# A change to a kernel

A Trainium2 kernel in raw Bass. Each change is traced through the code before it is run; then its result is given, and at the end why.

## The inputs

From the reference program:

~~~python
D_MODEL = 2048
BATCH = 1
SEQ = 256
DEPTH = 1
N_META = 16
D_FF = 5632
FFN_RES = 0.5
EPS = 1e-6
DSA_HEADS = 8
DSA_HEAD_DIM = 128
DSA_WIDTH = DSA_HEADS * DSA_HEAD_DIM
IDX_HEADS = 16
IDX_DIM = 64
TOPK_MAX = 256
Q_BLOCK = 128
GLA_HEADS = 4
GLA_DK = 128
GLA_DV = 256
GLA_KEY_WIDTH = GLA_HEADS * GLA_DK
GLA_WIDTH = GLA_HEADS * GLA_DV
GLA_GATE_RANK = 16
GLA_TAU = 16.0
GLA_CHUNK = 64
MIX_WIDTH = DSA_WIDTH + GLA_WIDTH
IN_SPLITS = (DSA_WIDTH, DSA_WIDTH, DSA_WIDTH,
             IDX_HEADS * IDX_DIM, IDX_DIM, IDX_HEADS,
             GLA_KEY_WIDTH, GLA_KEY_WIDTH, GLA_WIDTH,
             GLA_GATE_RANK, GLA_WIDTH)
IN_WIDTH = sum(IN_SPLITS)
CHUNK = 64
D_RWKV = D_MODEL // 2
D_HGRN = D_MODEL - D_RWKV
RWKV_HEAD = 64
RWKV_HEADS = D_RWKV // RWKV_HEAD
DECAY_RANK = max(32, int(round(1.8 * D_RWKV ** 0.5 / 32)) * 32)
A_RANK = max(32, int(round(1.8 * D_RWKV ** 0.5 / 32)) * 32)
VRES_RANK = max(32, int(round(1.3 * D_RWKV ** 0.5 / 32)) * 32)
def setup_inputs(seed=0):
    out = dict(first_inputs(seed))
    for name, value in second_inputs(seed + 1).items():
        if name != "x":
            out[name + "_2"] = value
    return out
def setup_inputs(seed=0):
    import zlib
    import numpy as np
    out = dict(_drawn_inputs(seed))
    spreads = {}
    factors = {'b_gate': 8.0,
     'gla_norm_g': 3.945,
     'mix_post_g': 3.616,
     'ffn2_pre_g': 5.612,
     'ffn2_post_g': 8.0,
     'w_decay_up_2': 8.0,
     'a0_2': 6.233,
     'k_k_2': 200.0,
     'k_a_2': 5.042,
     'ln_x_w_2': 54.256,
     'ln_x_b_2': 200.0,
     'g_norm_w_2': 40.088,
     'ln_b_2': 2.809}
    for name, (base, spread) in spreads.items():
        noise = np.random.default_rng([zlib.crc32(name.encode()), seed]).standard_normal(out[name].shape)
        drawn = base * np.exp(spread * noise) if base else spread * noise
        out[name] = __import__('jax').numpy.asarray(drawn.astype(out[name].dtype))
    for name, factor in factors.items():
        out[name] = (out[name] * factor).astype(out[name].dtype)
    return out
~~~

## The kernel

This version passes the check below. Parts that the changes do not touch are left out, as marked.

~~~python
from contextlib import ExitStack
import concourse.bass as bass
from concourse import mybir
import numpy as np
ALU = mybir.AluOpType
ACT = mybir.ActivationFunctionType
AX = mybir.AxisListType
F32 = mybir.dt.float32
F32R = mybir.dt.float32r
U8 = mybir.dt.uint8
P = 128
D = 2048
DC = D // P
N_META = 16
SEQ = 256
T1 = N_META + SEQ
D_FF = 5632
FT = D_FF // P
# ... lines 19 to 21 left out
IDX_HEADS = 16
# ... lines 23 to 33 left out
        self.sem = ctx.enter_context(nc.semaphore(name))
        self.n = 0
    def on(self, instruction, by=1):
        instruction.then_inc(self.sem, by)
        self.n += by
        return instruction
class Machine:
    def __init__(self, nc, ctx):
        self.nc, self.ctx = nc, ctx
        self.signals = {}
        self.unit = 0
        self.group = 0
        self.pairs = 0
        self.squares = 0
    def sb(self, name, shape, dt=F32, ctx=None, side="left"):
        return (ctx or self.ctx).enter_context(self.nc.sbuf_tensor(name, shape, dt, side=side))
    def sig(self, name):
        if name not in self.signals:
            self.signals[name] = Signal(self.nc, self.ctx, name)
        return self.signals[name]
    def open_x(self, name):
        self.x_scope = self.ctx.enter_context(ExitStack())
        self.x_hi, self.x_lo = (self.sb(f"{name}_{part}", [P, DC, T1], F32R, self.x_scope, "right") for part in ("hi", "lo"))
# ... lines 57 to 61 left out
    def block(self):
        return self.nc.Block(no_gpsimd_drain=True)
# ... lines 64 to 73 left out
        self.base = {s: s.n for s in (self.summed, self.scaled, self.rooted)}
# ... lines 75 to 84 left out
        cleared = self.m.sig("acc_cleared")
# ... lines 86 to 113 left out
        self.m, self.h, self.T, self.gain, self.update, self.norm = m, h, T, gain, update, norm
        self.scaled, self.added = m.sig("update_scaled"), m.sig("residual_added")
        self.high, self.low = m.sig("x_high"), m.sig("x_low")
        self.base = {s: s.n for s in (self.scaled, self.added, self.high, self.low)}
    def dve(self, dve, middle):
        base = self.base
# ... lines 120 to 198 left out
        bank, start, stop = stage.bank(u)
# ... lines 200 to 220 left out
    first = 1 if feed is not None else 0
    last = max(count // 4 - 1, first)
# ... lines 223 to 235 left out
        def _(sp):
            over(sp, lambda i, u: ring.load(sp, i, u))
# ... lines 238 to 293 left out
    per_group, pairs, chunks = 1, 0, DC
# ... lines 295 to 304 left out
    def bank(self, u):
        return 0, True, True
    def tile(self, i, u):
        return self.out[:, bass.ds(4 * i + u, 1), 0:self.T].rearrange("p a t -> p (a t)")
# ... lines 309 to 344 left out
    per_group, pairs, norm, norm_rstd = 2, FT // 2, None, None
# ... lines 346 to 352 left out
        first = self.half * (FT // 2) * P
# ... lines 354 to 356 left out
    def bank(self, u):
        return u % 2, True, True
# ... lines 359 to 367 left out
        group, pair = self.g0 + u // 2, self.p0 + u // 2
# ... lines 369 to 392 left out
class Down:
    per_group, pairs = 2, 0
# ... lines 395 to 402 left out
        first = (self.half * 2 + u % 2) * self.chunks * P
# ... lines 404 to 408 left out
    def bank(self, u):
        return 0, u % 2 == 0, u % 2 == 1
    def tile(self, i, u):
        return self.y[:, bass.ds(2 * i + u // 2, 1), 0:self.T].rearrange("p a t -> p (a t)")
    def evacuate_act(self, act, i, u):
        m, group = self.m, self.g0 + u // 2
        if u % 2 == 1 and self.half == 0:
            act.wait_ge(m.units_done, self.n0 + 4 * i + u + 1 + SPLIT)
            act.activation(self.tile(i, u), m.dense_bank(group, 0)[:, 0:self.T], ACT.Copy).then_inc(m.banks_free, 1)
    def evacuate_dve(self, dve, i, u):
        m, group = self.m, self.g0 + u // 2
        if u % 2 == 1 and self.half == 1:
            dve.wait_ge(m.units_done, self.n0 + 4 * i + u + 1 + SPLIT)
            dve.tensor_tensor(self.tile(i, u), m.dense_bank(group, 0)[:, 0:self.T], self.tile(i, u),
                              ALU.add).then_inc(m.banks_free, 1)
# ... lines 424 to 430 left out
FREE_BANKS = [0, 1, 4, 5, 2, 6]
OUT_BANKS = [4, 5, 2, 6, 0, 1]
LEVELS = [64, 32, 16, 8, 4, 2, 1]
def make_masks(m, pool):
    made, full = m.sig("masks_made"), m.masks_full
    made.on(pool.memset(full[:, :, :], 0.0))
    pool.wait_ge(made.sem, made.n)
    for level, h in enumerate(LEVELS):
        view = full[:, level, :].rearrange("p (n a h) -> p n a h", a=2, h=h)[:, :, 1, :]
        made.on(pool.memset(view, 1.0))
        blocks = P // (2 * h)
        for base, sign in ((0, 1), (h - 1, -1)):
# ... lines 443 to 450 left out
def to_tokens(m, source, chunks, tiles, tokens, name):
    turned = m.sig("chunks_turned")
    bank = FREE_BANKS
    copied = [m.sig("turned_copied_act"), m.sig("turned_copied_dve")]
    groups = [(j, c) for j in range(len(tiles)) for c in range(0, chunks, 4)]
    turned0, copied0 = turned.n, [c.n for c in copied]
    with m.block() as block:
        @block.tensor
        def _(pe):
            for g, (j, c0) in enumerate(groups):
                t0, n = tiles[j]
                if g >= 4:
                    pe.wait_ge(copied[g % 2].sem, copied0[g % 2] + (g - 4) // 2 + 1)
# ... lines 464 to 467 left out
        def copy(eng, parity):
            for g, (j, c0) in enumerate(groups):
                if g % 2 == parity:
                    n = tiles[j][1]
                    dst, src = tokens[0:n, j, c0 * P:(c0 + 4) * P], m.ps[0:n, bank[g % 4], :]
                    eng.wait_ge(turned.sem, turned0 + g + 1)
# ... lines 474 to 476 left out
        def _(act):
            copy(act, 0)
        @block.vector
        def _(dve):
            copy(dve, 1)
def index_scores(m, proj, scores, scope):
# ... lines 483 to 485 left out
    keys, turned, scaled = m.sig("idx_keys_copied"), m.sig("idx_weights_turned"), m.sig("idx_weights_scaled")
    made, relued, added = m.sig("idx_logits_made"), m.sig("idx_relued"), m.sig("idx_added")
    masked = m.sig("idx_masked")
    with m.block() as block:
        @block.scalar
        def _(act):
            keys.on(act.activation(ik2[0:IDX_DIM, :], proj[0:IDX_DIM, 32, :], ACT.Copy))
            keys.on(act.activation(ik2[IDX_DIM:P, :], proj[0:IDX_DIM, 32, :], ACT.Copy))
        @block.tensor
        def _(pe):
            w = proj[IDX_DIM:IDX_DIM + IDX_HEADS, 32, :]
            for j, (t0, n) in enumerate(QUERIES):
                mm = pe.matmul(m.ps[0:n, 2, j * 32:j * 32 + IDX_HEADS], w[:, t0:t0 + n],
                               m.ident[IDX_DIM:IDX_DIM + IDX_HEADS, IDX_DIM:IDX_DIM + IDX_HEADS],
                               start=True, stop=True)
            turned.on(mm)
        @block.vector
        def _(dve):
            dve.wait_ge(turned.sem, turned.n)
            for j, (t0, n) in enumerate(QUERIES):
                scaled.on(dve.tensor_scalar(weights[0:n, j, :], m.ps[0:n, 2, j * 32:j * 32 + IDX_HEADS],
                                            float(IDX_HEADS) ** -0.5, None, ALU.mult))
    order = [(j, h) for j in range(len(QUERIES)) for h in range(IDX_HEADS)]
    made0, relued0, added0 = made.n, relued.n, added.n
    with m.block() as block:
        @block.tensor
        def _(pe):
            for x, (j, h) in enumerate(order):
                (t0, n), half = QUERIES[j], (h % 2) * IDX_DIM
                if x >= 4:
                    pe.wait_ge(relued.sem, relued0 + x - 3)
                made.on(pe.matmul(m.ps[0:n, FREE_BANKS[x % 4], 0:t0 + n], proj[half:half + IDX_DIM, 24 + h // 2, t0:t0 + n],
                                  ik2[half:half + IDX_DIM, 0:t0 + n], start=True, stop=True))
# ... lines 519 to 539 left out
        def _(pool):
            for j, (t0, n) in enumerate(QUERIES):
                acc = scores[0:n, j, 0:t0 + n]
                pool.wait_ge(added.sem, added0 + (j + 1) * IDX_HEADS)
                masked.on(pool.affine_select(out=acc, in_=acc, compare_op=ALU.is_ge, fill=MASKED, base=t0,
                                             pattern=[[-1, t0 + n]], channel_multiplier=1))
            pool.wait_ge(masked.sem, masked.n)
# ... lines 547 to 572 left out
def attend(m, proj, v_tokens, bias, o, scope):
    H = DSA_HEADS
# ... lines 575 to 578 left out
    made, biased, peaked = m.sig("attn_products"), m.sig("attn_biased"), m.sig("attn_peaks")
    exped, inverted, normed = m.sig("attn_exps"), m.sig("attn_inverted"), m.sig("attn_normed")
    turned, copied, out_made, out_copied = (m.sig("attn_turned"), m.sig("attn_turned_copied"),
                                            m.sig("attn_outputs"), m.sig("attn_outputs_copied"))
    for j, (t0, n) in enumerate(QUERIES):
# ... lines 584 to 586 left out
        base = {s: s.n for s in (made, biased, peaked, exped, inverted, normed, turned, copied, out_made,
                                 out_copied)}
        groups = [(half, i) for half in range(2) for i in range(len(keys))]
        with m.block() as block:
            @block.tensor
            def _(pe):
# ... lines 593 to 597 left out
                for g, (half, i) in enumerate(groups):
                    s0, sn = keys[i]
                    if g >= 2:
                        pe.wait_ge(copied.sem, base[copied] + g - 1)
# ... lines 602 to 606 left out
                for half in range(2):
                    pe.wait_ge(copied.sem, base[copied] + (half + 1) * len(keys))
# ... lines 609 to 639 left out
            def _(act):
# ... lines 641 to 644 left out
                for g, (half, i) in enumerate(groups):
                    sn = keys[i][1]
                    act.wait_ge(turned.sem, base[turned] + g + 1)
# ... lines 648 to 650 left out
def decay_attention(m, name, q, k, b, T, v_tokens, v0, dv_chunks, out, out0):
    H = 4
# ... lines 653 to 657 left out
    cleared = m.sig("decay_cleared")
    with ExitStack() as scope:
# ... lines 660 to 664 left out
        base = {s: s.n for s in (diff_q, diff_k, exped, q_made, k_made, paired, chosen)}
# ... lines 666 to 672 left out
        with m.block() as block:
# ... lines 674 to 692 left out
            def _(dve):
# ... lines 694 to 699 left out
                def choose(level):
                    n = T if level == L else span(level)[0]
                    dve.wait_ge(paired.sem, base[paired] + level + 1)
                    if level == 0:
                        dve.wait_ge(cleared.sem, cleared.n + 2)
# ... lines 705 to 751 left out
            def _(act):
                for level in range(L):
                    n = span(level)[0]
                    act.wait_ge(diff_q.sem, base[diff_q] + level + 1)
                    act.wait_ge(diff_k.sem, base[diff_k] + level + 1)
                    exped.on(act.activation(e[:, level % 2, :, 0:n], e[:, level % 2, :, 0:n], ACT.Exp))
# ... lines 758 to 764 left out
        base = {s: s.n for s in (exped, q_made, k_made, paired, chosen)}
        with m.block() as block:
# ... lines 767 to 799 left out
            def _(pe):
# ... lines 801 to 812 left out
                for g in range(len(tiles) * dv_chunks):
                    j, c = g // dv_chunks, g % dv_chunks
                    tn = tiles[j][1]
                    for h in range(H):
                        for i in range(j + 1):
# ... lines 818 to 823 left out
                            mm = pe.matmul(m.ps[:, OUT_BANKS[g], h * tn:(h + 1) * tn], v_tokens[0:sn, i, col:col + P],
                                           pairs, start=i == 0, stop=i == j)
                    paired.on(mm)
def gla(m, dram, proj, gates, v_tokens, scope):
    H = GLA_HEADS
    b = m.sb("gla_log_decay", [P, H, T1], ctx=scope)
    steps, made, logs = m.sig("gla_steps"), m.sig("gla_gate_logits"), m.sig("gla_logs")
    base = {s: s.n for s in (steps, made, logs)}
# ... lines 832 to 838 left out
            def _(sp):
                loaded.on(sp.dma_start(up[:, :], dram["w_gate_up"][0]), 16)
            @block.tensor
            def _(pe):
                pe.wait_ge(loaded.sem, 16)
                for h in range(H):
                    made.on(pe.matmul(m.ps[:, h, 0:T1], up[:, h * P:(h + 1) * P], proj[0:16, 16, :],
                                      start=True, stop=True))
# ... lines 847 to 861 left out
            def _(act):
                act.wait_ge(steps.sem, base[steps] + 5)
                logs.on(act.activation(size[:, :, :], size[:, :, :], ACT.Exp, scale=-1.0))
                act.wait_ge(logs.sem, base[logs] + 1)
                logs.on(act.activation(size[:, :, :], size[:, :, :], ACT.Ln, bias=1.0))
# ... lines 867 to 869 left out
        for t0, n in tiles:
            steps.on(dve.tensor_tensor_scan(b[:, h, t0:t0 + n], m.ones[:, 0:n], b[:, h, t0:t0 + n], 0.0,
                                            ALU.mult, ALU.add))
def norm_heads(m, name, o, per_head, eps, gain, gates):
    squared, summed, scaled = m.sig("head_squares"), m.sig("head_sums"), m.sig("head_norm_steps")
    rooted, gated = m.sig("head_roots"), m.sig("head_gates")
    base = {s: s.n for s in (squared, summed, scaled, rooted, gated)}
    chunks, T = o.shape[1], o.shape[2]
    heads = chunks // per_head
    cols = gain.shape[1]
    with ExitStack() as scope:
        sq = m.sb(f"{name}_head_squares", [P, chunks, T], ctx=scope)
        inv = m.sb(f"{name}_head_rstd", [P, heads, T], ctx=scope)
        with m.block() as block:
            @block.scalar
            def _(act):
                for h in range(heads):
                    part = slice(h * per_head, (h + 1) * per_head)
# ... lines 888 to 894 left out
            def _(pe):
                for h in range(heads):
                    pe.wait_ge(squared.sem, base[squared] + h + 1)
                    for c in range(per_head):
                        mm = pe.matmul(m.ps[:, h, 0:T], m.ones[:, :], sq[:, h * per_head + c, :], start=c == 0,
                                       stop=c == per_head - 1)
                    summed.on(mm)
# ... lines 902 to 916 left out
            def _(pool):
                for c in range(0, chunks, 2):
                    pair = c // (2 * per_head)
# ... lines 920 to 925 left out
D_RWKV = D // 2
PAIRS = D_RWKV // P
HEAD = 64
CHUNK = 64
# ... lines 930 to 936 left out
STEPS = [level for level in reversed(range(len(LEVELS))) if 2 * LEVELS[level] <= CHUNK]
def lane(e):
    return slice(e * HEAD, (e + 1) * HEAD)
class Masks64:
    def __init__(self, m, scope):
        n = len(STEPS)
        self.all = m.sb("masks64", [P, n + 3, CHUNK], ctx=scope)
        self.heads = m.sb("same_head", [P, P], ctx=scope)
        made, filled = m.sig("masks64_made"), m.sig("same_head_made")
        with m.block() as block:
            @block.vector
            def _(dve):
                for x, level in enumerate(STEPS + [None, None, len(LEVELS)]):
                    if level is None:
                        continue
                    for e in range(2):
                        made.on(dve.tensor_copy(self.all[lane(e), x, :], m.masks[lane(e), level, lane(e)]))
# ... lines 954 to 967 left out
        self.strict, self.causal, self.equal = n, n + 1, n + 2
    def wide(self, x):
        return self.all[:, x:x + 1, :].broadcast_to([P, PAIRS, CHUNK])
# ... lines 971 to 982 left out
    made, gated, steps = m.sig("lora_made"), m.sig("rwkv_gates"), m.sig("rwkv_steps")
# ... lines 984 to 988 left out
        base = {s: s.n for s in (made, gated, steps, summed, act_steps)}
        with m.block() as block:
            @block.sync
            def _(sp):
                loaded.on(sp.dma_start(up[lane(0), :], dram["w_decay_up_2"][0]), 16)
                loaded.on(sp.dma_start(up[lane(1), :], dram["a_up_2"][0]), 16)
            @block.scalar
            def _(act):
                tanhed.on(act.activation(proj[lane(0), 32, :], proj[lane(0), 32, :], ACT.Tanh))
                for x in range(2 * PAIRS):
                    c, dst, bias = x // 2, (sums, beta)[x % 2], (col["w_decay0"], col["a0"])[x % 2]
                    act.wait_ge(made.sem, base[made] + x + 1)
                    gated.on(act.activation(dst[:, c, :], m.ps[:, x % 4, 0:SEQ], ACT.Sigmoid, bias=bias[:, c:c + 1]))
# ... lines 1002 to 1012 left out
            def _(dve):
                steps.on(dve.tensor_tensor(alpha[:, :, :], k, wide_column(col["k_k"]), ALU.mult))
                dve.wait_ge(steps.sem, base[steps] + 1)
                steps.on(dve.tensor_tensor(tmp[:, :, :], alpha[:, :, :], alpha[:, :, :], ALU.mult))
                steps.on(dve.tensor_scalar(small[:, :], col["k_a"], -1.0, 1.0, ALU.mult, ALU.add))
        base = {s: s.n for s in (steps, summed, act_steps)}
        with m.block() as block:
            @block.tensor
            def _(pe):
                head_sums(pe, m, masks.heads[:, :], tmp, 0, summed)
                pe.wait_ge(steps.sem, base[steps] + 5)
                head_sums(pe, m, masks.heads[:, :], bonus, 4, summed)
            @block.scalar
            def _(act):
                act.wait_ge(summed.sem, base[summed] + 4)
                act_steps.on(act.activation(halves(tmp[:, :, :]), sums_view(m, 0), ACT.Sqrt))
# ... lines 1029 to 1043 left out
def rwkv_decays(m, proj, sums, alpha, beta, bonus, tmp, last):
    steps, act_steps = m.sig("rwkv_steps"), m.sig("rwkv_act_steps")
    r, k, v = proj[:, 0:PAIRS, :], proj[:, PAIRS:2 * PAIRS, :], proj[:, 2 * PAIRS:3 * PAIRS, :]
    base = {s: s.n for s in (steps, act_steps)}
    with m.block() as block:
        @block.vector
        def _(dve):
# ... lines 1051 to 1064 left out
            steps.on(dve.tensor_tensor(k, k, tmp[:, :, :], ALU.mult))
            steps.on(dve.tensor_tensor(beta[:, :, :], beta[:, :, :], tmp[:, :, :], ALU.mult))
            m.marks = (exclusive, used_alpha, used_r)
        @block.scalar
        def _(act):
            exclusive, used_alpha, used_r = m.marks
            act.wait_ge(steps.sem, exclusive)
            act_steps.on(act.activation(tmp[:, :, :], tmp[:, :, :], ACT.Exp, scale=-DECAY))
            act.wait_ge(steps.sem, used_alpha)
            act_steps.on(act.activation(tmp[:, :, :], sums[:, :, :], ACT.Exp, scale=-DECAY))
            act_steps.on(act.activation(last[:, :, :], sums.rearrange("p a (c t) -> p a c t", t=CHUNK)[:, :, :, CHUNK - 1],
                                        ACT.Exp, scale=-DECAY))
# ... lines 1077 to 1095 stand in the diff
        for pair in range(PAIRS):
            for e in range(2):
# ... lines 1098 to 1255 stand in the diff
    base = {s: s.n for s in (summed, steps, act_steps)}
    with ExitStack() as scope:
        sq = m.sb("gn_squares", [P, PAIRS, SEQ], ctx=scope)
        with m.block() as block:
            @block.tensor
            def _(pe):
                head_sums(pe, m, masks.heads[:, :], o, 0, summed)
                pe.wait_ge(act_steps.sem, base[act_steps] + 2)
                head_sums(pe, m, masks.heads[:, :], sq, 4, summed)
            @block.scalar
            def _(act):
                act_steps.on(act.activation(z, z, ACT.Silu))
                act.wait_ge(steps.sem, base[steps] + 1)
                act_steps.on(act.activation(sq[:, :, :], o, ACT.Square))
                act.wait_ge(steps.sem, base[steps] + 2)
                act_steps.on(act.activation(sq[:, :, :], sq[:, :, :], ACT.Sqrt))
# ... lines 1272 to 1293 left out
    steps, act_steps = m.sig("hgrn_steps"), m.sig("hgrn_act_steps")
# ... lines 1295 to 1359 left out
def layer_norm_out(m, y, out):
    w, b = column(m, "ln_w_2"), column(m, "ln_b_2")
    added, squared, summed = m.sig("ln_added"), m.sig("ln_squared"), m.sig("ln_sums")
    steps, rooted, normed, biased = m.sig("ln_steps"), m.sig("ln_rooted"), m.sig("ln_normed"), m.sig("ln_biased")
    turned, copied, stored = m.sig("out_turned"), m.sig("out_copied"), m.sig("stored")
    centred = m.sig("ln_centred")
    T = SEQ
    with ExitStack() as scope:
# ... lines 1368 to 1370 left out
        with m.block() as block:
# ... lines 1372 to 1401 left out
            def _(pe):
                for c in range(DC):
                    pe.wait_ge(added.sem, c + 1)
                    mm = pe.matmul(m.ps[:, 6, 0:T], m.ones[:, :], y[:, c, :], start=c == 0, stop=c == DC - 1)
                summed.on(mm)
                for c in range(DC):
                    if c % 4 == 0:
                        pe.wait_ge(squared.sem, c // 4 + 1)
                    mm = pe.matmul(m.ps[:, 7, 0:T], m.ones[:, :], sq[:, c, :], start=c == 0, stop=c == DC - 1)
                summed.on(mm)
        rows = sq[:, :, :].rearrange("p (j a) t -> p j (a t)", j=2)
        with m.block() as block:
            @block.tensor
            def _(pe):
                for g in range(8):
                    j, c0 = g % 2, 4 * (g // 2)
                    for c in range(4):
                        mm = pe.transpose(m.ps[:, g, c * P:(c + 1) * P], y[:, c0 + c, j * P:(j + 1) * P],
                                          m.ident[:, :])
                    turned.on(mm)
            @block.vector
            def _(dve):
                for g in range(8):
                    j, c0 = g % 2, 4 * (g // 2)
                    dve.wait_ge(turned.sem, g + 1)
                    copied.on(dve.tensor_copy(rows[:, j, c0 * P:(c0 + 4) * P], m.ps[:, g, :]))
            @block.sync
            def _(sp):
                for g in range(8):
                    j, c0 = g % 2, 4 * (g // 2)
                    sp.wait_ge(copied.sem, g + 1)
                    stored.on(sp.dma_start(out[0, j * P:(j + 1) * P, c0 * P:(c0 + 4) * P],
                                           rows[:, j, c0 * P:(c0 + 4) * P]), 16)
                sp.wait_ge(stored.sem, stored.n)
# ... lines 1436 to 1442 left out
def set_up(m, dram, first):
    made, loaded = m.sig("constants_made"), m.sig("tokens_loaded")
    params_loaded, turned, copied = m.sig("params_loaded"), m.sig("tokens_turned"), m.sig("turned_copied")
    halved = m.sig("gains_halved")
    loaded0 = loaded.n
    with ExitStack() as scope:
# ... lines 1449 to 1489 left out
        with m.block() as block:
            @block.tensor
            def _(pe):
                pe.wait_ge(params_loaded.sem, params_loaded.n)
                for j in range(3):
                    mm = pe.transpose(m.ps[:, 7, j * P:(j + 1) * P], rows[:, j, :], m.ident[:, :])
                turned.on(mm)
                pe.wait_ge(loaded.sem, ready)
                for c in range(DC):
                    if c >= 4:
                        pe.wait_ge(copied.sem, copied0 + c - 4 + 2)
                    for j, (t0, n) in enumerate(TILES):
                        mm = pe.transpose(m.ps[:, c % 4, t0:t0 + n], tokens[0:n, j, c * P:(c + 1) * P],
# ... lines 1503 to 1505 left out
            def _(dve):
                dve.wait_ge(turned.sem, turned0 + 1)
                copied.on(dve.tensor_copy(m.columns[:, :, :].rearrange("p a b -> p (a b)"),
                                          m.ps[:, 7, 0:3 * P]))
                dve.wait_ge(copied.sem, copied0 + 1)
                for x, name in enumerate(("ffn1_post_g", "ffn2_post_g")):
                    halved.on(dve.tensor_scalar(m.half_gain[:, x, :], column(m, name), 0.5, None, ALU.mult))
                for c in range(DC):
                    dve.wait_ge(turned.sem, turned0 + c + 2)
# ... lines 1515 to 1518 left out
def build(nc, dram, out):
    with ExitStack() as ctx:
        m = Machine(nc, ctx)
        m.param = {}
        m.ps = ctx.enter_context(nc.psum_tensor("ps", [P, 8, 512], F32))
# ... lines 1524 to 1528 left out
        m.ident = m.sb("ident", [P, P])
# ... lines 1530 to 1535 left out
        m.masks = m.sb("masks", [P, len(LEVELS) + 1, P], U8)
# ... lines 1537 to 1547 left out
        stored = m.sig("stored")
# ... lines 1549 to 1602 left out
        with ExitStack() as scope:
            proj = m.sb("rwkv_proj", [P, 33, SEQ], ctx=scope)
            feed = make_feed(m, h, SEQ, None, (y, m.half_gain[:, 1, :], m.rstd_post))
            with ExitStack() as inner:
                differences = m.sb("shift_differences", [P, 2, SEQ], ctx=inner)
                dense(m, rwkv_stage(proj, differences), hgrn_stage(None), feed)
            y_scope.close()
            o_dsa_scope.close()
            m.close_x()
            masks = Masks64(m, scope)
            alpha, beta, bonus = (m.sb(f"rwkv_{x}", [P, PAIRS, SEQ], ctx=scope) for x in ("alpha", "beta", "bonus"))
            last = m.sb("rwkv_last_decay", [P, PAIRS, SEQ // CHUNK], ctx=scope)
            with ExitStack() as inner:
                sums, tmp = (m.sb(f"rwkv_{x}", [P, PAIRS, SEQ], ctx=inner) for x in ("sums", "tmp"))
                rwkv_vectors(m, dram, proj, masks, sums, alpha, beta, bonus, tmp)
# ... lines 1618 to 1628 stand in the diff
        with ExitStack() as scope:
            proj = m.sb("hgrn_proj", [P, 32, SEQ], ctx=scope)
            dense(m, hgrn_stage(proj), out_stage(None, w_out_2), make_feed(m, h, SEQ))
            with ExitStack() as inner:
                b = m.sb("hgrn_log_decay", [P, 8, SEQ], ctx=inner)
                m.close_x()
                hgrn_gates(m, proj, b[:, :, :], inner)
                tokens = m.sb("hgrn_tokens", [P, 2, D // 2], ctx=inner)
                to_tokens(m, proj[:, 16:24, :], 8, TILES[0:2], tokens, "hgrn")
                for g in range(2):
                    heads = slice(4 * g, 4 * g + 4)
                    decay_attention(m, f"hgrn{g}", proj[:, heads, :], proj[:, 8 + 4 * g:12 + 4 * g, :], b[:, heads, :],
# ... lines 1641 to 1649 left out
def ffn_stages(m, dram, name, T, y, scope, declare=True):
    def buffer(part, shape, dt=F32):
# ... lines 1652 to 1680 left out
~~~

## The check

Each version is built for the chip and then run in the instruction-level simulator with its race detector on. The run must end, and the outputs must be finite and agree with the reference within bounds. A version can fail by a data race, a semaphore race, a deadlock, NaN or inf, wrong values, a read of memory that it has not written, or a refusal by the build. The simulator fills memory that was never written with NaN and refuses most reads of bytes that still belong to an earlier tile. The race detector takes semaphore waits and drains, with what follows from them, as order. Queue order serves between TensorE's matmuls and transposes, except in the row-tile case below; on another engine it does not order a compute instruction's write after an earlier compute instruction's read, whatever the distance. It also counts as data races, when nothing orders them, two engines on one PSUM bank and 32-partition quadrant, reads included; two matmuls from different row tiles of one tiling mode into one bank and quadrant; and two Pool instructions in which different Q7 cores both read or both write the same 16 partitions, the cores being counted from each operand's start partition. A wait on an engine's compute instruction covers its earlier compute instructions. Most reads of SBUF or PSUM bytes last written under another tensor's name are refused, padding included.

## Change 1, to the kernel above

~~~diff
--- before.py
+++ after.py
@@ -1077,19 +1077,25 @@
             act.wait_ge(steps.sem, used_r)
             act_steps.on(act.activation(tmp[:, :, :], sums[:, :, :], ACT.Exp, scale=DECAY))
 class Rwkv:
+    CHUNKS = SEQ // CHUNK
+    LEVEL_COUNT = len(STEPS)
+    MASKED_JOBS, PLAIN_JOBS = 4, 3
+    SCAN_STEPS = 4
+    Y_BANK, X_BANK, XT_BANK, RHS_BANK, SA_BANK, STATE_BANK, JOB_BANK = range(7)
+    OUT_BANK = RHS_BANK
     def __init__(self, m, scope, proj, last, alpha, beta, masks, out):
         self.m, self.masks, self.last, self.out = m, masks, last, out
         self.r, self.k, self.v = (proj[:, a * PAIRS:(a + 1) * PAIRS, :] for a in range(3))
         self.alpha, self.beta = alpha, beta
-        def tile(name, n=2):
-            return m.sb(f"rwkv_{name}", [P, n, PAIRS, CHUNK], ctx=scope)
+        def tile(name, n=2, width=CHUNK):
+            return m.sb(f"rwkv_{name}", [P, n, PAIRS, width], ctx=scope)
         self.tok = {name: tile(f"{name}_tokens") for name in ("beta", "k", "v")}
         self.lb, self.lk, self.mb, self.mk = (tile(x) for x in ("lb", "lk", "mb", "mk"))
-        self.level, self.x, self.xt, self.y = (tile(x) for x in ("level", "x", "xt", "y"))
+        self.xt_block = tile("xt_block", 2, P)
+        self.level_block, self.y_block = (tile(x, 1, P)[:, 0] for x in ("level_block", "y_block"))
+        self.x, self.xt, self.y = (tile(x, 1)[:, 0] for x in ("x", "xt", "y"))
         self.rhs, self.sa, self.state = (tile(x, 1)[:, 0] for x in ("rhs", "sa", "state"))
         self.fresh = self.rhs
-    def flat(self, x):
-        return x.rearrange("p a b -> p (a b)")
     def bank(self, b):
         return self.m.ps[:, b, :].rearrange("p (a b) -> p a b", b=CHUNK)
     def heads(self, pe, bank, terms, signal):
@@ -1098,158 +1104,206 @@
                 for x, (lhs, rhs) in enumerate(terms):
                     mm = pe.matmul(self.bank(bank)[lane(e), pair, :], lhs(e, pair), rhs(e, pair), start=x == 0,
                                    stop=x == len(terms) - 1)
-        return signal.on(mm)
-    def prepare(self, first):
-        m, masks = self.m, self.masks
-        made, kept = m.sig("rwkv_products"), m.sig("rwkv_kept")
-        copied = m.sig("rwkv_turned")
-        ident = m.ident
+        signal.on(mm)
+    def pairs(self, pe, bank, blocks, rhs, signal):
+        for pair in range(PAIRS):
+            mm = pe.matmul(self.bank(bank)[:, pair, :], blocks[:, pair, :], rhs(pair), start=True, stop=True)
+        signal.on(mm)
+    def jobs(self, c):
+        unit, masks, b = self.m.ident, self.masks, c % 2
+        def part(x):
+            return lambda e, p: x[lane(e), p, c * CHUNK:(c + 1) * CHUNK]
+        def turned(e, p):
+            return unit[lane(e), lane(e)]
+        return [(part(self.beta), part(self.alpha), self.lb[:, b], masks.strict),
+                (part(self.beta), turned, self.tok["beta"][:, b], None),
+                (part(self.k), part(self.alpha), self.lk[:, b], masks.strict),
+                (part(self.k), turned, self.tok["k"][:, b], None),
+                (part(self.beta), part(self.r), self.mb[:, b], masks.causal),
+                (part(self.v), turned, self.tok["v"][:, b], None),
+                (part(self.k), part(self.r), self.mk[:, b], masks.causal)]
+    def pauses(self, i):
+        steps = [("scan", i - 1, g) for g in range(self.SCAN_STEPS)] if i >= 1 else []
+        if i + 1 < self.CHUNKS:
+            steps += [("job", i + 1, x) for x in range(self.MASKED_JOBS + self.PLAIN_JOBS)]
+        return steps
+    def run(self):
+        m, masks, CHUNKS, LEVEL_COUNT = self.m, self.masks, self.CHUNKS, self.LEVEL_COUNT
+        MASKED_JOBS, PLAIN_JOBS, JOBS = self.MASKED_JOBS, self.PLAIN_JOBS, self.MASKED_JOBS + self.PLAIN_JOBS
+        last = LEVEL_COUNT - 1
+        cleared, levelled = m.sig("rwkv_cleared"), m.sig("inverse_levels")
+        y_made, y_kept, y_split = m.sig("inverse_y_made"), m.sig("inverse_y_kept"), m.sig("inverse_y_split")
+        x_grown, xt_grown = m.sig("inverse_x_grown"), m.sig("inverse_xt_grown")
+        x_kept, xt_kept, xt_split = m.sig("inverse_x_kept"), m.sig("inverse_xt_kept"), m.sig("inverse_xt_split")
+        job_made, job_kept, job_copied = m.sig("rwkv_products"), m.sig("rwkv_kept"), m.sig("rwkv_turned")
+        made, kept = m.sig("scan_products"), m.sig("scan_kept")
+        advanced, stored = m.sig("scan_states"), m.sig("scan_outputs")
+        CLEARS = 5
+        def alone(x):
+            return lambda e, p: x[lane(e), p, :]
         def part(x, c):
-            t0 = (first + c) * CHUNK
-            return lambda e, p: x[lane(e), p, t0:t0 + CHUNK]
-        def held(x, c):
-            return lambda e, p: x[lane(e), c, p, :]
-        def unit(e, p):
-            return ident[lane(e), lane(e)]
-        jobs = []
-        for c in range(2):
-            jobs += [((part(self.beta, c), part(self.alpha, c)), self.lb[:, c], masks.strict),
-                     ((part(self.k, c), part(self.alpha, c)), self.lk[:, c], masks.strict),
-                     ((part(self.beta, c), part(self.r, c)), self.mb[:, c], masks.causal),
-                     ((part(self.k, c), part(self.r, c)), self.mk[:, c], masks.causal),
-                     ((part(self.beta, c), unit), self.tok["beta"][:, c], None),
-                     ((part(self.k, c), unit), self.tok["k"][:, c], None),
-                     ((part(self.v, c), unit), self.tok["v"][:, c], None)]
-        masked = [x for x, job in enumerate(jobs) if job[2] is not None]
-        plain = [x for x, job in enumerate(jobs) if job[2] is None]
-        base = {s: s.n for s in (made, kept, copied)}
-        with m.block() as block:
-            @block.tensor
-            def _(pe):
-                for x, (term, _, mask) in enumerate(jobs):
-                    if x >= 8:
-                        if jobs[x - 8][2] is not None:
-                            pe.wait_ge(kept.sem, base[kept] + masked.index(x - 8) + 1)
-                        else:
-                            pe.wait_ge(copied.sem, base[copied] + plain.index(x - 8) + 1)
-                    self.heads(pe, x % 8, [term], made)
-            @block.vector
-            def _(dve):
-                for x in masked:
-                    dve.wait_ge(made.sem, base[made] + x + 1)
-                    kept.on(dve.tensor_tensor(jobs[x][1], self.bank(x % 8), masks.wide(jobs[x][2]), ALU.mult))
-            @block.scalar
-            def _(act):
-                for x in plain:
-                    act.wait_ge(made.sem, base[made] + x + 1)
-                    copied.on(act.activation(jobs[x][1], self.bank(x % 8), ACT.Copy))
-        levelled, y_made, y_kept = m.sig("inverse_levels"), m.sig("inverse_y_made"), m.sig("inverse_y_kept")
-        grown, x_kept = m.sig("inverse_grown"), m.sig("inverse_kept")
-        base = {s: s.n for s in (levelled, y_made, y_kept, grown, x_kept)}
-        last = len(STEPS) - 1
+            return lambda e, p: x[lane(e), p, c * CHUNK:(c + 1) * CHUNK]
         with m.block() as block:
             @block.gpsimd
             def _(pool):
-                for s in range(len(STEPS)):
-                    for c in range(2):
-                        if s >= 1:
-                            pool.wait_ge(y_made.sem, base[y_made] + 2 * (s - 1) + c + 1)
+                for x in (self.level_block, self.xt_block[:, 0], self.y_block, self.xt_block[:, 1], self.state):
+                    cleared.on(pool.memset(x, 0.0))
+                pool.wait_ge(cleared.sem, CLEARS)
+                for i in range(CHUNKS):
+                    pool.wait_ge(job_kept.sem, MASKED_JOBS * i + 1)
+                    for s in range(LEVEL_COUNT):
+                        if i or s:
+                            pool.wait_ge(y_made.sem, LEVEL_COUNT * i + s)
                         if s == 1:
-                            pool.wait_ge(x_kept.sem, base[x_kept] + 2 * c + 2)
-                        levelled.on(pool.tensor_tensor(self.level[:, c], self.lb[:, c], masks.wide(s), ALU.mult))
+                            pool.wait_ge(xt_kept.sem, (LEVEL_COUNT + 1) * i + 2)
+                        for e in range(2):
+                            levelled.on(pool.tensor_tensor(self.level_block[lane(e), :, lane(e)],
+                                                           self.lb[lane(e), i % 2],
+                                                           masks.wide(s)[lane(e)], ALU.mult))
                 pool.wait_ge(levelled.sem, levelled.n)
             @block.tensor
             def _(pe):
-                for s in range(len(STEPS)):
-                    for c in range(2):
-                        pe.wait_ge(levelled.sem, base[levelled] + 2 * s + c + 1)
-                        rhs = unit if s == 0 else held(self.x, c)
-                        if s >= 1:
-                            pe.wait_ge(x_kept.sem, base[x_kept] + 4 * (s - 1) + 2 * c + 2)
-                        self.heads(pe, c, [(held(self.level, c), rhs)], y_made)
-                    if s == 0:
-                        continue
-                    for c in range(2):
-                        pe.wait_ge(y_kept.sem, base[y_kept] + 2 * (s - 1) + c + 1)
+                def job(c, x):
+                    left, right, _, _ = self.jobs(c)[x]
+                    if x % 2 == 0 and MASKED_JOBS * c + x // 2 > 0:
+                        pe.wait_ge(job_kept.sem, MASKED_JOBS * c + x // 2)
+                    if x % 2 == 1 and PLAIN_JOBS * c + x // 2 > 0:
+                        pe.wait_ge(job_copied.sem, PLAIN_JOBS * c + x // 2)
+                    self.heads(pe, self.JOB_BANK + x % 2, [(left, right)], job_made)
+                def scan(c, g):
+                    def held(x):
+                        return lambda e, p: x[lane(e), c % 2, p, :]
+                    if g == 0:
+                        pe.wait_ge(job_kept.sem, MASKED_JOBS * (c + 1))
+                        pe.wait_ge(job_copied.sem, PLAIN_JOBS * (c + 1))
+                        pe.wait_ge(cleared.sem, CLEARS)
+                        if c:
+                            pe.wait_ge(advanced.sem, 2 * c)
+                            pe.wait_ge(stored.sem, c)
+                        self.heads(pe, self.RHS_BANK, [(part(self.alpha, c), alone(self.state)),
+                                                       (held(self.lk), held(self.tok["v"]))], made)
+                    if g == 1:
+                        pe.wait_ge(kept.sem, 2 * c + 1)
+                        pe.wait_ge(xt_split.sem, 2 * LEVEL_COUNT * (c + 1))
+                        self.pairs(pe, self.SA_BANK, self.xt_block[:, c % 2], lambda p: self.rhs[:, p, :], made)
+                    if g == 2:
+                        pe.wait_ge(kept.sem, 2 * c + 2)
+                        self.heads(pe, self.STATE_BANK, [(held(self.tok["beta"]), alone(self.sa)),
+                                                         (held(self.tok["k"]), held(self.tok["v"]))], made)
+                    if g == 3:
+                        self.heads(pe, self.OUT_BANK, [(alone(self.state), part(self.r, c)),
+                                                       (alone(self.sa), held(self.mb)),
+                                                       (held(self.tok["v"]), held(self.mk))], made)
+                def pause(i, n):
+                    for kind, c, x in self.pauses(i)[n:n + 1]:
+                        (scan if kind == "scan" else job)(c, x)
+                for x in range(JOBS):
+                    job(0, x)
+                for i in range(CHUNKS):
+                    for s in range(LEVEL_COUNT):
+                        pe.wait_ge(levelled.sem, 2 * (LEVEL_COUNT * i + s + 1))
+                        if s == 0:
+                            self.pairs(pe, self.Y_BANK, self.level_block, lambda p: masks.all[:, masks.equal, :],
+                                       y_made)
+                            pause(i, 0)
+                            continue
+                        pe.wait_ge(x_kept.sem, last * i + s)
+                        self.pairs(pe, self.Y_BANK, self.level_block, lambda p: self.x[:, p, :], y_made)
+                        pause(i, 2 * s - 1)
                         if s < last:
-                            self.heads(pe, 2 + 2 * c, [(held(self.xt, c), held(self.y, c))], grown)
-                        self.heads(pe, 3 + 2 * c, [(held(self.y, c), held(self.xt, c))], grown)
+                            pe.wait_ge(y_kept.sem, last * i + s)
+                            pe.wait_ge(xt_split.sem, 2 * (LEVEL_COUNT * i + s))
+                            self.pairs(pe, self.X_BANK, self.xt_block[:, i % 2], lambda p: self.y[:, p, :], x_grown)
+                        pe.wait_ge(y_split.sem, 2 * (last * i + s))
+                        pe.wait_ge(xt_kept.sem, (LEVEL_COUNT + 1) * i + s + 1)
+                        self.pairs(pe, self.XT_BANK, self.y_block, lambda p: self.xt[:, p, :], xt_grown)
+                        pause(i, 2 * s)
+                for n in range(self.SCAN_STEPS):
+                    pause(CHUNKS, n)
             @block.scalar
             def _(act):
-                for s in range(1, len(STEPS)):
-                    for c in range(2):
-                        act.wait_ge(y_made.sem, base[y_made] + 2 * s + c + 1)
-                        y_kept.on(act.activation(self.y[:, c], self.bank(c), ACT.Copy))
+                def job(c, x):
+                    if x % 2 == 1:
+                        act.wait_ge(job_made.sem, JOBS * c + x + 1)
+                        job_copied.on(act.activation(self.jobs(c)[x][2], self.bank(self.JOB_BANK + 1), ACT.Copy))
+                def scan(c, g):
+                    if g == 0:
+                        act.wait_ge(made.sem, 4 * c + 1)
+                        kept.on(act.activation(self.rhs, self.bank(self.RHS_BANK), ACT.Copy))
+                    if g == 1:
+                        act.wait_ge(made.sem, 4 * c + 2)
+                        kept.on(act.activation(self.sa, self.bank(self.SA_BANK), ACT.Copy))
+                    if g == 3:
+                        act.wait_ge(made.sem, 4 * c + 4)
+                        stored.on(act.activation(self.out[:, :, c * CHUNK:(c + 1) * CHUNK], self.bank(self.OUT_BANK),
+                                                 ACT.Copy))
+                def pause(i, n):
+                    for kind, c, x in self.pauses(i)[n:n + 1]:
+                        (scan if kind == "scan" else job)(c, x)
+                def split(i, s):
+                    act.wait_ge(xt_kept.sem, (LEVEL_COUNT + 1) * i + s + 2)
+                    for e in range(2):
+                        xt_split.on(act.activation(self.xt_block[lane(e), i % 2, :, lane(e)], self.xt[lane(e)],
+                                                   ACT.Copy))
+                act.wait_ge(cleared.sem, CLEARS)
+                for x in range(JOBS):
+                    job(0, x)
+                for i in range(CHUNKS):
+                    for s in range(LEVEL_COUNT):
+                        if s >= 1:
+                            act.wait_ge(y_made.sem, LEVEL_COUNT * i + s + 1)
+                            y_kept.on(act.activation(self.y, self.bank(self.Y_BANK), ACT.Copy))
+                            pause(i, 2 * s - 1)
+                        split(i, s)
+                        pause(i, 2 * s)
+                for n in range(self.SCAN_STEPS):
+                    pause(CHUNKS, n)
             @block.vector
             def _(dve):
-                for c in range(2):
-                    dve.wait_ge(y_made.sem, base[y_made] + c + 1)
-                    x_kept.on(dve.tensor_tensor(self.x[:, c], self.bank(c), masks.wide(masks.equal), ALU.add))
-                    x_kept.on(dve.tensor_tensor(self.xt[:, c], self.level[:, c], masks.wide(masks.equal), ALU.add))
-                n = base[grown]
-                for s in range(1, len(STEPS)):
-                    for c in range(2):
-                        n += 1 if s == last else 2
-                        dve.wait_ge(grown.sem, n)
+                def job(c, x):
+                    if x % 2 == 0:
+                        _, _, out, mask = self.jobs(c)[x]
+                        dve.wait_ge(job_made.sem, JOBS * c + x + 1)
+                        job_kept.on(dve.tensor_tensor(out, self.bank(self.JOB_BANK), masks.wide(mask), ALU.mult))
+                def scan(c, g):
+                    if g == 2:
+                        dve.wait_ge(made.sem, 4 * c + 3)
+                        advanced.on(dve.tensor_tensor(self.fresh, self.bank(self.STATE_BANK), self.state, ALU.add))
+                    if g == 3:
+                        dve.wait_ge(advanced.sem, 2 * c + 1)
+                        dve.wait_ge(made.sem, 4 * c + 4)
+                        decay = self.last[:, :, c:c + 1].broadcast_to([P, PAIRS, CHUNK])
+                        advanced.on(dve.tensor_tensor(self.state, self.fresh, decay, ALU.mult))
+                def pause(i, n):
+                    for kind, c, x in self.pauses(i)[n:n + 1]:
+                        (scan if kind == "scan" else job)(c, x)
+                def first_level(i):
+                    dve.wait_ge(y_made.sem, LEVEL_COUNT * i + 1)
+                    x_kept.on(dve.tensor_tensor(self.x, self.bank(self.Y_BANK), masks.wide(masks.equal), ALU.add))
+                    if i:
+                        dve.wait_ge(xt_split.sem, 2 * LEVEL_COUNT * i)
+                    for e in range(2):
+                        xt_kept.on(dve.tensor_tensor(self.xt[lane(e)], self.level_block[lane(e), :, lane(e)],
+                                                     masks.wide(masks.equal)[lane(e)], ALU.add))
+                dve.wait_ge(cleared.sem, CLEARS)
+                for x in range(JOBS):
+                    job(0, x)
+                for i in range(CHUNKS):
+                    first_level(i)
+                    pause(i, 0)
+                    for s in range(1, LEVEL_COUNT):
+                        dve.wait_ge(y_kept.sem, last * i + s)
+                        for e in range(2):
+                            y_split.on(dve.tensor_copy(self.y_block[lane(e), :, lane(e)], self.y[lane(e)]))
+                        pause(i, 2 * s - 1)
                         if s < last:
-                            x_kept.on(dve.tensor_tensor(self.x[:, c], self.bank(2 + 2 * c), self.x[:, c], ALU.add))
-                        else:
-                            x_kept.on(dve.engine_nop())
-                        x_kept.on(dve.tensor_tensor(self.xt[:, c], self.bank(3 + 2 * c), self.xt[:, c], ALU.add))
-    def scan(self, first):
-        m = self.m
-        made, kept, advanced = m.sig("scan_products"), m.sig("scan_kept"), m.sig("scan_states")
-        stored = m.sig("scan_outputs")
-        base = {s: s.n for s in (made, kept, advanced, stored)}
-        def held(x, c):
-            return lambda e, p: x[lane(e), c, p, :]
-        def alone(x):
-            return lambda e, p: x[lane(e), p, :]
-        def part(x, c):
-            t0 = (first + c) * CHUNK
-            return lambda e, p: x[lane(e), p, t0:t0 + CHUNK]
-        with m.block() as block:
-            @block.tensor
-            def _(pe):
-                for c in range(2):
-                    if c:
-                        pe.wait_ge(advanced.sem, base[advanced] + 2 * c)
-                    self.heads(pe, 0, [(part(self.alpha, c), alone(self.state)),
-                                       (held(self.lk, c), held(self.tok["v"], c))], made)
-                    pe.wait_ge(kept.sem, base[kept] + 2 * c + 1)
-                    self.heads(pe, 1, [(held(self.xt, c), alone(self.rhs))], made)
-                    pe.wait_ge(kept.sem, base[kept] + 2 * c + 2)
-                    self.heads(pe, 2, [(held(self.tok["beta"], c), alone(self.sa)),
-                                       (held(self.tok["k"], c), held(self.tok["v"], c))], made)
-                    self.heads(pe, 3 + c, [(alone(self.state), part(self.r, c)),
-                                           (alone(self.sa), held(self.mb, c)),
-                                           (held(self.tok["v"], c), held(self.mk, c))], made)
-            @block.scalar
-            def _(act):
-                for c in range(2):
-                    act.wait_ge(made.sem, base[made] + 4 * c + 1)
-                    kept.on(act.activation(self.rhs, self.bank(0), ACT.Copy))
-                    act.wait_ge(made.sem, base[made] + 4 * c + 2)
-                    kept.on(act.activation(self.sa, self.bank(1), ACT.Copy))
-                    act.wait_ge(made.sem, base[made] + 4 * c + 4)
-                    t0 = (first + c) * CHUNK
-                    stored.on(act.activation(self.out[:, :, t0:t0 + CHUNK], self.bank(3 + c), ACT.Copy))
-            @block.vector
-            def _(dve):
-                for c in range(2):
-                    dve.wait_ge(made.sem, base[made] + 4 * c + 3)
-                    advanced.on(dve.tensor_tensor(self.fresh, self.bank(2), self.state, ALU.add))
-                    dve.wait_ge(advanced.sem, base[advanced] + 2 * c + 1)
-                    dve.wait_ge(made.sem, base[made] + 4 * c + 4)
-                    decay = self.last[:, :, first + c:first + c + 1].broadcast_to([P, PAIRS, CHUNK])
-                    advanced.on(dve.tensor_tensor(self.state, self.fresh, decay, ALU.mult))
-    def start(self):
-        m = self.m
-        cleared = m.sig("state_cleared")
-        with m.block() as block:
-            @block.vector
-            def _(dve):
-                cleared.on(dve.memset(self.state, 0.0))
+                            dve.wait_ge(x_grown.sem, (last - 1) * i + s)
+                            x_kept.on(dve.tensor_tensor(self.x, self.bank(self.X_BANK), self.x, ALU.add))
+                        dve.wait_ge(xt_grown.sem, last * i + s)
+                        xt_kept.on(dve.tensor_tensor(self.xt, self.bank(self.XT_BANK), self.xt, ALU.add))
+                        pause(i, 2 * s)
+                for n in range(self.SCAN_STEPS):
+                    pause(CHUNKS, n)
 def rwkv_finish(m, masks, o, bonus, z, out):
     gn_w, gn_b = column(m, "ln_x_w_2"), column(m, "ln_x_b_2")
     summed, steps, act_steps = m.sig("rwkv_head_sums"), m.sig("rwkv_steps"), m.sig("rwkv_act_steps")
@@ -1618,11 +1672,7 @@
                 rwkv_decays(m, proj, sums, alpha, beta, bonus, tmp, last)
             with ExitStack() as inner:
                 o = proj[:, 2 * PAIRS:3 * PAIRS, :]
-                scan = Rwkv(m, inner, proj, last, alpha, beta, masks, o)
-                scan.start()
-                for first in range(0, SEQ // CHUNK, 2):
-                    scan.prepare(first)
-                    scan.scan(first)
+                Rwkv(m, inner, proj, last, alpha, beta, masks, o).run()
             o_rwkv = m.sb("o_rwkv", [P, PAIRS, SEQ], side="right")
             rwkv_finish(m, masks, o, bonus, proj[:, 3 * PAIRS:4 * PAIRS, :], o_rwkv[:, :, :])
         m.open_x("x_again")
~~~

### Trace

1. Hunks in order.
 - Class constants: CHUNKS 4, LEVEL_COUNT 6, banks Y0 X1 XT2 RHS3 SA4 STATE5 JOB6 (and 7), OUT=3.
 - Tiles: `xt_block` [P,2,8,128]; `level_block`, `y_block` [P,8,128]; `x`, `xt`, `y` are single; `flat` is gone.
 - `pairs` does one 128-row matmul per pair over block-diagonal operands.
 - `jobs` and `pauses` are new. `run` replaces `prepare`, `scan` and `start` with one block on Pool, PE, ACT and DVE, using absolute waits.
 - The call site makes one `.run()`.

2. Do absolute waits start from zero? `run` is called once, and the printed lines use its signal names nowhere else. The semaphores go from 13 to 17 in this class.

3. Slot counts. `pauses(0)` has 7 entries, `pauses(1)` and `pauses(2)` have 4+7=11, `pauses(3)` has 4, `pauses(4)` has 4. Each engine visits n=0, then 2s-1 and 2s for s=1..5, which is 0..10. All 11 fit, and the tail loop runs scan 3.

4. Counts per chunk: y_made 6, x_kept 1+4=5, xt_kept 2+5=7, xt_split 12, y_kept 5, y_split 10, x_grown 4, xt_grown 5, levelled 12, job_kept 4, job_copied 3, made 4, kept 2, advanced 2, stored 1. The PE wait `(LEVEL_COUNT + 1) * i + s + 1` at i=0, s=1 is 2, and at i=3, s=5 is 27, that is 21+2+4. `split` waits 7i+s+2: 2 first, 28 last, the total. `2 * (last * i + s)` ends at 40, also the total. All agree.

5. Are the blocks' off-diagonals written? Pool clears `level_block`, both halves of `xt_block`, `y_block` and `state`; Pool, ACT and DVE wait `cleared` at 5 before writing into them. PE reaches `y_block` through y_split, `xt_block` through xt_split, and waits cleared itself for `state`. Later writes touch only `[lane(e), :, lane(e)]`, so the zeros stay.

6. Algebra. The first Y is level_block.T times `masks.all[:, masks.equal, :]`, a stacked identity (the passing code adds the same row as the identity), giving level.T per head as before. The other products keep the old left and right operands. Scan's SA uses the xt block of c%2, the old xt.

7. `level_block` overwrite. At s=1 DVE may still be reading it for xt; `pool.wait_ge(xt_kept.sem, 7i+2)` holds that. At other levels, y_made 6i+s covers PE's read. Pool's e=1 writes are counted from partition 64, so cores 0-3 serve 64-127, whereas the memset used cores 4-7. Pool waits `cleared` between them. Later levels keep the same core mapping.

8. `xt` is single now: can DVE overwrite it while ACT's `split` reads? For s<5 PE waits xt_split 2(6i+s) before X, and DVE waits xt_grown later. At s=5 that X branch is skipped. ACT's order is split(i,4), slot 8, then y_kept number 5i+5; DVE waits y_kept 5i+5 before its s=5 copies, and that covers split(i,4). At the next chunk `dve.wait_ge(xt_split.sem, 12i)` covers split(i-1,5). The same y_kept link orders split(i,5)'s write after split(i,4)'s.

9. `y` and `y_block`. ACT writes y at s after y_made 6i+s+1; PE issued that Y after the previous XT, which waited y_split, so DVE's copy and PE's X read are over. DVE rewrites `y_block` after xt_grown of the previous level. At i=1, s=1, y_split 10 was waited in chunk 0's last level. `x` in place: PE waited x_kept before Y, then x_grown reaches DVE, ordering the same-engine read after write. The skill's VectorE page says DRAIN does not give that; the semaphore chain does.

10. `xt_block` halves. Chunk i writes half i%2, scan(i-1) reads the other. split(i+1,0) writes scan(i-1)'s half after xt_kept 7(i+1)+2, which follows y_made 6(i+1)+1, issued after slot 1 of chunk i. Within a chunk, split(i,s) follows xt_grown, hence X's read.

11. Job buffers. At i=2, job(3,0) makes DVE write lb[1], read by Pool for chunk 1 and followed by PE waits on levelled 24; job_made 22 comes after them. lk, mb, mk and tok half 1 are read by scan(1) in slots 0-3, jobs start at slot 4, and job_made covers the earlier PE reads. At i=0 jobs start at slot 0 into untouched half 1.

12. PSUM. Bank 0: DVE reads s=0, PE's s=1 waits x_kept 5i+1; ACT's read is followed by y_split, waited before XT. Bank 1: X at s follows x_kept 5i+s. Bank 2: XT follows xt_kept 7i+s+1. Bank 3: g3 comes after kept 2c+1, and g0 of the next waits stored. Bank 4: the next g1 follows kept 2c+2. Bank 5: the next g2 follows advanced 2c+2. Bank 6 has only DVE and bank 7 only ACT, and waits 4c+x//2 and 3c+x//2 free them. Each has one reader at a time, ordered. `heads` keeps each row tile on its own quadrants.

13. Recurrence buffers. `fresh` is `rhs`: DVE writes it after made 4c+3, past PE's g1; ACT rewrites it after PE's g0 waited advanced 2c+2. DVE's g3 waits advanced 2c+1 and made 4c+4 before touching state. `out` aliases v: chunk c's out is written after made 4c+4, whereas job(c,5) read v one chunk earlier; columns of other chunks are disjoint.

14. Cycle? At i=1: PE Y0, g0; DVE first_level; ACT split 0 then kept 3-of-scan slot (kept 1); PE Y1, g1 waits kept 1, satisfied; ACT y_kept, then kept 2; DVE y_split; PE X, XT, g2 waits kept 2, which ACT gives before split(1,1). DVE g2 at slot 2, g3 at slot 3 after y_split of s=2; PE gives g3 right after Y2, before X. Slot 6's job waits DVE's slot 4. At i=3 only four slots are filled, and in the tail the same order holds. Each wait points to an earlier slot or the producer's same slot, so no cycle forms.

15. Legality. SBUF pairs all start at the same partition (0 or 64); each DVE op has at most one PSUM input; Pool touches only SBUF; matmuls write 64 fp32 columns. Space: old tiles 51200 B per partition, new 28672+8192+8192+6144+6144=57344, growth 6144 B. Scope plus proj, masks and vectors is about 118.7 KB; the total cannot be formed because some allocations are left out.

16. Weighing. The riskiest access is DVE's s=5 write of single `xt` beside ACT's split(i,4), closed by `dve.wait_ge(y_kept.sem, last * i + s)`. The residual doubts are the unseen space total and builder handling of sliced broadcasts. The expectation is that it passes.

Verdict before the run: it passes the check (chance of passing: 87 in 100).

### Result

The version passed the check.

## Why change 1 passed

A near version failed with a data race:

~~~text
PsumBankConflict: PSUM bank conflict (core 0): Activation READ(ps) and the earlier DVE READ(ps) both use PSUM bank 0, partitions 0-31, and nothing orders them: the earlier instruction is DVE instruction #1233 and engine Activation is only synchronized with DVE instructions through #1231.
Prior Instruction I-14182 : DVE TensorCopy wait:S[inverse_y_made]>=2 out=[dt.float32@rwkv_y_block_set:[[1024, 64], [128, 8], [1, 64]]] in=[dt.float32@ps_set:[[4096, 64], [1, 512]]]  update:S[inverse_y_split]++1
[cut]
~~~

From that version to this one:

~~~diff
--- before.py
+++ after.py
@@ -1293,8 +1293,7 @@
                     pause(i, 0)
                     for s in range(1, LEVEL_COUNT):
-                        dve.wait_ge(y_made.sem, LEVEL_COUNT * i + s + 1)
+                        dve.wait_ge(y_kept.sem, last * i + s)
                         for e in range(2):
-                            y_split.on(dve.tensor_copy(self.y_block[lane(e), :, lane(e)],
-                                                       self.bank(self.Y_BANK)[lane(e)]))
+                            y_split.on(dve.tensor_copy(self.y_block[lane(e), :, lane(e)], self.y[lane(e)]))
                         pause(i, 2 * s - 1)
                         if s < last:
~~~

The easiest place to break was the split of each new Y product. ACT reads bank 0 in `act.activation(self.y, self.bank(self.Y_BANK), ACT.Copy)`, and DVE must then fill `y_block` from the same values.

In the near version DVE waited for y_made and read bank 0 itself. At i=0, s=1 that wait is 6*0+1+1 = 2, the message's `S[inverse_y_made]>=2`. ACT waits for the same count, so nothing ordered the two reads. The message names DVE #1233 reading bank 0 and writing `rwkv_y_block_set`, against an Activation read synchronized only through #1231.

Here `dve.wait_ge(y_kept.sem, last * i + s)` makes DVE wait for ACT's copy, and DVE reads `self.y[lane(e)]` in SBUF. The s=0 read of bank 0 by DVE is separated from ACT's s=1 read by PE's wait on `x_kept` at 5i+1.

The deciding rule stands in the message and in the Trainium skill's PSUM page: two engines on one bank and quadrant collide, reads against reads included.

By the code, the same wait also keeps DVE's s=5 write of `xt` behind ACT's `split(i,4)`. The near version's message does not reach that pair; not run.

On a chip. No chip run of this version is shown, and a pass in the simulator leaves that open.

The trace in hindsight. The forecast was right. Steps 8 and 12 decided it: step 8 found the `y_kept` link that protects `xt` at s=5, and step 12 found one ordered reader at a time on bank 0. The near version's message confirms the bank 0 risk; step 16 ranked the `xt` access above it, closed by the same line.

Step 13 is false in "job(c,5) read v one chunk earlier": for c=1 to 3 that job runs in trip c-1 and scan c's output in trip c+1 or the tail, two trips later.

Step 6 takes the stacked identity from how passing code uses it, since part of `make_masks` is left out. Step 15 could not total the space; the build's success settles that doubt and the sliced broadcasts.

To carry over. When work is split so that two engines consume one matmul result, check whether both read the PSUM bank after the same product count, and which wait orders the second consumer behind the first, including for any single buffer that this wait also protects.
